# A change to a kernel

A Trainium2 kernel in raw Bass. Each change is traced through the code before it is run; then its result is given, and at the end why.

## The inputs

From the reference program:

~~~python
D_MODEL = 1024
BATCH = 1
SEQ = 256
DEPTH = 2
N_A_LAYERS = DEPTH // 2
N_B_LAYERS = DEPTH - N_A_LAYERS
CHUNK = 128
A_EXPAND = 2
A_WIDTH = A_EXPAND * D_MODEL
A_GROUPS = 16
A_GROUP_DIM = A_WIDTH // A_GROUPS
HEAD_DIM = 64
N_Q_HEADS = D_MODEL // HEAD_DIM
N_KV_HEADS = max(1, N_Q_HEADS // 8)
Q_PER_KV = N_Q_HEADS // N_KV_HEADS
B_WIDTH = N_Q_HEADS * HEAD_DIM
KV_WIDTH = N_KV_HEADS * HEAD_DIM
WINDOW = 128
ROPE_THETA = 10000.0
EPS = 1e-5
DEPTH_2 = 1
N_HEADS_NA = 8
N_HEADS_DIL = 8
D_NA = N_HEADS_NA * HEAD_DIM
D_DIL = N_HEADS_DIL * HEAD_DIM
D_MIX = D_NA + D_DIL
GRID_W = 64
NA_ROWS_MAX = 8
NA_COLS = 16
DIL_CONFIGS = ((128, 1), (512, 4), (2048, 16))
Q_BLOCK = 128
PEER_HEADS = 8
PEER_NKEYS = 128
PEER_N = PEER_NKEYS * PEER_NKEYS
PEER_DKEY = 256
PEER_TOPK = 16
PEER_TOKEN_BLOCK = 128
EPS_2 = 1e-6
_drawn_inputs = setup_inputs
def setup_inputs(seed=0):
    out = dict(first_inputs(seed))
    for name, value in second_inputs(seed + 1).items():
        if name != "x":
            out[name + "_2"] = value
    return out
def setup_inputs(seed=0):
    import zlib
    import numpy as np
    out = dict(_drawn_inputs(seed))
    spreads = {}
    factors = {'a_norm_g': 2.884,
     'a_ln_g': 7.664,
     'a_ln_b': 7.675,
     'a_bs': 3.901,
     'kv_norm_g': 5.844,
     'b_kv': 2.689,
     'b_norm_g': 5.599,
     'b_bq': 6.683,
     'b_sinks': 2.951,
     'norm1_g_2': 3.843,
     'na_rpb_2': 2.723,
     'out_norm_na_g_2': 60.495,
     'out_norm_dil_g_2': 57.524,
     'final_g_2': 22.632,
     'norm2_g_2': 15.012}
    for name, (base, spread) in spreads.items():
        noise = np.random.default_rng([zlib.crc32(name.encode()), seed]).standard_normal(out[name].shape)
        drawn = base * np.exp(spread * noise) if base else spread * noise
        out[name] = __import__('jax').numpy.asarray(drawn.astype(out[name].dtype))
    for name, factor in factors.items():
        out[name] = (out[name] * factor).astype(out[name].dtype)
    return out
~~~

## The kernel

This version passes the check below. Parts that the changes do not touch are left out, as marked.

~~~python
from contextlib import ExitStack
import numpy as np
import concourse.bass as bass
from concourse import mybir
F32 = mybir.dt.float32
F32R = mybir.dt.float32r
F16 = mybir.dt.float16
U32 = mybir.dt.uint32
I32 = mybir.dt.int32
ALU = mybir.AluOpType
ACT = mybir.ActivationFunctionType
AX_X = mybir.AxisListType.X
P = 128
T = 256
NT = T // P
# ... lines 16 to 20 left out
HD = 64
NPAIR = 8
NMOD = 6 * D // P
NK = 128
PH = 8
TOPK = 16
# ... lines 27 to 38 left out
C_WQ = C_COUT + KC
TOP = 24
OWN = 64
TD = T - OWN
ROUNDS = TD // 8
HOT = TOP + ROUNDS
EARLY = NK - 2
C_U = C_WQ + 2 * PH
# ... lines 47 to 49 left out
V_ROW = (C_U + EARLY) * P
assert C_WQ % RING == 2 and (C_U + EARLY) % RING == 0 and LATE % 4 == 0
# ... lines 52 to 56 left out
ROWS = [TOPK // (a + 1) for a in range(TOPK)]
STARTS = [sum(ROWS[:a]) for a in range(TOPK)]
NCAND = sum(ROWS)
GATE_SCALE = 2.0 ** 15
GROUPS = OWN // 4
# ... lines 62 to 73 left out
class Chain:
    def __init__(self, eng, sem):
        self.eng, self.sem, self.n = eng, sem, 0
    def mark(self, ins):
        self.n += 1
        ins.then_inc(self.sem, 1)
        return self.n
    def after(self, n):
        self.eng.wait_ge(self.sem, n)
    def __call__(self, ins):
        self.after(self.mark(ins))
# ... lines 85 to 97 left out
def two_block_kernel(nc, stream, xT, vecs, cI, cB, rows, wsT, adaT, att_bias, skT, spill, out):
    with ExitStack() as ctx:
        def sb(name, shape, dt=F32):
            return ctx.enter_context(nc.sbuf_tensor(name, shape, dt))
        def sem(name):
            return ctx.enter_context(nc.semaphore(name))
# ... lines 104 to 109 left out
        ident, iota = idio[:, 0:P], idio[:, P:2 * P]
# ... lines 111 to 120 left out
        base_hot = nc.lookup_mloc(tmp[3]).addr
        O1 = nc.alloc_sbuf_tensor_at("O1", [P, 8, NK], F32, offset=base_hot)
        O2a = nc.alloc_sbuf_tensor_at("O2a", [P, 4, NK], F16, offset=base_hot + 8 * NK * 4)
        gate_w = nc.alloc_sbuf_tensor_at("gate_w", [P, T], F32, offset=base_hot + 10 * NK * 4)
        O2b = nc.alloc_sbuf_tensor_at("O2b", [P, 2, 4, NK], F16, offset=base_hot + 12 * NK * 4)
        gate_h = gate_w[:, :].bitcast(F16).rearrange("p (t x) -> p t x", x=2)
# ... lines 127 to 132 stand in the diff
        ident_h = own_list("ident_h", 0, [P, P], F16)
        own_i1 = own_list("own_i1", 1, [P, P], F16)
        own_gate = own_list("own_gate", 2, [P, OWN])
        own_row = own_list("own_row", 3, [P, OWN], I32)
# ... lines 137 to 142 stand in the diff
        def at(name, kib, shape, dt=F32):
            off = int(kib * 1024)
            assert off + int(np.prod(shape[1:])) * 4 <= T * NK * 4, name
            return nc.alloc_sbuf_tensor_at(name, shape, dt, offset=base + off)
# ... lines 147 to 184 left out
        on = at("on", 95, [P, NT, P])
# ... lines 186 to 193 left out
        below = at("below", TOP, [P, NT * PH, TOPK, NCAND], I32)
        qt = at("qt", 68, [P, 2, T])
        sc = at("sc", 70, [P, 2, NT, NK])
        v16 = at("v16", 72, [P, NT, 2 * PH, TOPK])
        i16 = at("i16", 74, [P, NT, 2 * PH, TOPK], U32)
        cand = at("cand", 76, [P, NT * PH, NCAND])
        cid = at("cid", 79.5, [P, NT * PH, NCAND])
        best = at("best", 83, [P, NT * PH, TOPK])
# ... lines 202 to 214 stand in the diff
        fgr = at("fgr", 12, [P, D])
        yo = at("yo", 16, [P, NT, D])
        unread = at("unread", 32, [P, NT, D])
# ... lines 218 to 226 left out
        small_rc = small[:, 144:152].rearrange("p (a k) -> p a k", a=2)
        mv = small[:, 152:156]
        rstd, st0, st1 = small[:, 156:158], small[:, 158:160], small[:, 160:162]
# ... lines 230 to 239 stand in the diff
        vec_in, c_in, a_in, b_in, sk_in = sem("vec_in"), sem("c_in"), sem("a_in"), sem("b_in"), sem("sk_in")
        x_in = [sem(f"x_in{i}") for i in range(2)]
        first_in = [sem(f"first_in{i}") for i in range(2)]
# ... lines 243 to 248 left out
            sem("sum_ready"), sem("psn_ready"), sem("m_ready"), sem("root_ready"), sem("r_ready"))
        rt_ready, rtok_ready, add_ready = sem("rt_ready"), sem("rtok_ready"), sem("add_ready")
# ... lines 251 to 257 stand in the diff
        own_gated, own_turned, own_w_ready = sem("own_gated"), sem("own_turned"), sem("own_w_ready")
        fetch_in = [sem(f"fetch_in{i}") for i in range(3)]
# ... lines 260 to 282 left out
        lists_ready, lt_mm, lt_ready, exp_in, exp_ready = (
            sem("lists_ready"), sem("lt_mm"), sem("lt_ready"), sem("exp_in"), sem("exp_ready"))
# ... lines 285 to 301 left out
        def _(sp):
# ... lines 303 to 313 left out
            def half_tiles(i):
                pair, half = i % 4, slice(i // 4 * 512, i // 4 * 512 + 512)
                return stream[C_COUT + 2 * pair:C_COUT + 2 * pair + 2].rearrange("a p n -> p a n")[:, :, half]
            def place(c):
                if C_U + EARLY <= c < C_D:
                    return c + EARLY
                if C_D <= c < C_D + EARLY:
# ... lines 321 to 327 left out
            def row(lo, n):
# ... lines 329 to 336 left out
            sp.dma_start(cb[:, :], row(0, D)).then_inc(c_in, 16)
# ... lines 338 to 344 left out
            for k, loads in enumerate(later):
                for j in range(RING):
                    load(RING * (k + 1) + j)
                    if j == 1:
                        for dst, src, done in loads:
                            sp.dma_start(dst, src).then_inc(done, 16)
# ... lines 351 to 408 left out
        def _(act):
# ... lines 410 to 412 left out
            def load_ada(n, g=None):
                act.wait_ge(ada_used, up(n - 1, g, 2))
                src = adaT[n:n + 1].rearrange("a p n -> p a n") if g is None else ada_pairs[n % 2][:, bass.ds(g + n // 2, 1), :]
                act.dma_start(ada[:, n % 2:n % 2 + 1, :], src).then_inc(ada_in[n % 2], 16)
            def load_bias(m, g=None):
                act.wait_ge(s_ready, up(8 + m - 1, g, 2))
                src = att_bias[m:m + 1].rearrange("a p n -> p a n") if g is None else bias_pairs[m % 2][:, bass.ds(g + m // 2, 1), :]
                act.dma_start(bias[:, m % 2:m % 2 + 1, :], src).then_inc(bias_in[m % 2], 16)
            def hi(c, g=None):
# ... lines 422 to 425 left out
                act.activation(WH[:, slot, :], raw[:, slot, :], ACT.Copy).then_inc(h_done, 1)
# ... lines 427 to 435 left out
            for half, came, done in ((slice(0, CW // 2), first_in, half_high), (slice(CW // 2, CW), raw_in, h_done)):
                for c in range(2):
                    act.wait_ge(came[c], 16)
                    act.activation(WH[:, c, half], raw[:, c, half], ACT.Copy).then_inc(done, 1)
# ... lines 440 to 450 left out
            def v_step(q):
                act.wait_ge(chunk_done, 2 * q + 2)
                for t in range(NT):
                    act.activation(V[:, t, q * T:(q + 1) * T], ps[:, q % 2 * 2 + t, 0:T], ACT.Copy).then_inc(v_out, 1)
# ... lines 455 to 469 left out
            def y_high(n, g=None):
                act.wait_ge(yf_ready, up(n + 1, g, 2))
                act.activation(tiles(YH, n, g, 2), tmp[4 + n % 2][:, :].unsqueeze(1), ACT.Copy).then_inc(yh_ready, 1)
# ... lines 473 to 489 left out
            def sq_gained(n, g=None):
                act.wait_ge(x_ready, up(8 + n + 1, g, 4))
                act.wait_ge(sacc_done, up(8 + 2 * n - 1, g, 8))
                act.activation(tmp[4][:, :].unsqueeze(1), tiles(x, n, g, 4), ACT.Square).then_inc(sq_ready, 1)
# ... lines 494 to 496 left out
            def sq_tile(k, src, ready, value, n, g, per):
# ... lines 498 to 500 left out
                act.activation(tmp[4][:, :].unsqueeze(1), tiles(src, n, g, per), ACT.Square).then_inc(sq_ready, 1)
            def aout_after(n, g=None):
                for i, XH in enumerate((X1H, X2H)):
                    act.wait_ge(xg_ready, up(2 * n + i + 1, g, 4))
                    act.activation(tiles(XH, n, g, 2), tmp[2 * i + n % 2][:, :].unsqueeze(1),
                                   ACT.Copy).then_inc(xh_ready, 1)
# ... lines 507 to 525 left out
            act.activation(R[:, 1, :], ps[:, 7, T:2 * T], ACT.Copy).then_inc(spread_out, 1)
# ... lines 527 to 542 left out
            def pt_out(p, g, blocks):
# ... lines 544 to 546 left out
                for h in range(2):
                    act.activation(pT[:, h, 0:blocks, :].rearrange("p k t -> p (k t)"), ps[:, 6 + h, 0:blocks * P],
                                   ACT.Copy).then_inc(pt_ready, 1)
            def swa_step(m, g=None):
                if m < 8:
                    hi(C_QG + 3 + 2 * m, g)
                    if g is None and m == 2:
                        act.wait_ge(vt_mm, 1)
                        act.activation(vB[:, :, :].rearrange("p t d -> p (t d)"), ps[:, 2, T:2 * T],
                                       ACT.Copy).then_inc(v_ready, 1)
# ... lines 557 to 560 left out
                if g is not None or m >= 3:
                    act.wait_ge(yf_ready, up(AG + m - 2, g, 2))
                    act.activation(tiles(YH, m - 2, g, 2), tmp[4 + (m + 1) % 2][:, :].unsqueeze(1),
                                   ACT.Copy).then_inc(yh_ready, 1)
# ... lines 565 to 587 left out
            def gained_high(n):
                act.wait_ge(xg_ready, 2 * KC + n + 1)
                act.activation(XGH[:, n, 0:T], tmp[n % 2][:, :], ACT.Copy).then_inc(xh_ready, 1)
# ... lines 591 to 605 left out
            def vf_out(n, bank):
                act.wait_ge(chunk_done, v2_chunk(n) + 1)
                act.activation(vF[:, n, :], ps[:, bank, 0:T + 2], ACT.Copy).then_inc(vf_ready, 1)
# ... lines 609 to 639 left out
            def mix_step(m, g=None):
                if m < 8:
# ... lines 642 to 644 left out
                    act.activation(qs[:, m % 2, :], ps[:, m % 2, 0:T], ACT.Copy).then_inc(qt_ready, 1)
# ... lines 646 to 676 left out
            def norm_high(n):
                act.wait_ge(yf_ready, AG + 8 + n + 1)
                act.activation(YH[:, 1 + n, :], gained_out[n], ACT.Copy).then_inc(yh_ready, 1)
            steps(act, mix_step, 8)
            exps(15, None, False)
            for h, turned in enumerate(((pt_first, 1), (pt_mm, 16))):
# ... lines 683 to 685 left out
                act.activation(pT[:, h, 0:4, :].rearrange("p k t -> p (k t)"), ps[:, 6 + h, 0:4 * P],
                               ACT.Copy).then_inc(pt_ready, 1)
# ... lines 688 to 713 left out
            def xtok_out(i, turned):
                act.wait_ge(tr_mm, turned)
                link.mark(act.activation(xtok[:, i // 2, i % 2 * 512:i % 2 * 512 + 512], ps[:, xtok_bank(i), :], ACT.Copy))
# ... lines 717 to 725 left out
            def qt_out(n, g=None):
# ... lines 727 to 729 left out
                act.activation(qt[:, n % 2, :], ps[:, n % 2, 0:T], ACT.Copy).then_inc(qt_ready, 1)
            def sc_out(n, g=None):
# ... lines 732 to 734 left out
                act.activation(sc[:, n % 2, :, :].rearrange("p t n -> p (t n)"), ps[:, 2 + n % 2, 0:T],
                               ACT.Copy).then_inc(sc_ready, 1)
# ... lines 737 to 744 left out
            for i in range(2):
                link.mark(act.activation(g2b[:, i * 512:i * 512 + 512], ps[:, (6, 3)[i], :], ACT.Copy))
# ... lines 747 to 756 left out
            def early_gelu(j, g=None):
                act.wait_ge(chunk_done, up(C_U + j + 1, g, 4))
                act.activation(tiles(A, j, g, 4), ps[:, j % 2:j % 2 + 1, 0:T], ACT.Gelu).then_inc(gelu_ready, 1)
            def early_step(j, g=None):
                hi(C_U + 3 + j, g)
                early_gelu(j, g)
                if g is None and j == 0:
                    sc_out(2 * PH - 1)
# ... lines 765 to 782 stand in the diff
            def hot_second(e):
                o = O2b[:, e % 2, :, :].rearrange("p k n -> p (k n)")
# ... lines 785 to 788 left out
            def gates_out(e):
                act.wait_ge(gate_mm, 2 * e + 2)
                src = ps[:, gate_bank(e):gate_bank(e) + 2, :].rearrange("p b (t n) -> p (b t) n", t=4)
                act.activation(A[:, in_place(e):NK, 8 * e:8 * e + 8].rearrange("p j t -> p t j"),
                               src[:, :, in_place(e):NK], ACT.Copy, scale=1.0 / GATE_SCALE).then_inc(gate_out, 1)
            def gelu_round(m):
                j, n = TOP + m, 8 * (m + 1)
                act.wait_ge(chunk_done, C_U + j + 1)
                act.activation(ps[:, j % 2, 0:n], ps[:, j % 2, 0:n], ACT.Gelu)
# ... lines 798 to 804 stand in the diff
                    hot_second(e + 1)
                gates_out(e)
# ... lines 807 to 809 left out
            def w_high(j):
                if j >= 2 and j < NK - 1:
                    act.wait_ge(chunk_done, C_D + j - 1)
                act.activation(wv_of(j)[:, :, 0], A[:, j, 0:TD], ACT.Copy).then_inc(wh_ready, 1)
            w_high(0)
            w_high(1)
            def up_step(i, g=None):
                tm = tmp[i % 2]
                act.wait_ge(chunk_done, up(C_U + HOT + i + 1, g, 4))
                if g is not None or i >= 2:
                    act.wait_ge(w_ready, up(i - 1, g, 4))
                act.activation(tm[:, :], ps[:, i % 2, T:2 * T], ACT.Copy).then_inc(half_ready, 1)
                hi(C_U + HOT + 3 + i, g)
                act.wait_ge(pre_ready, up(i + 1, g, 4))
                act.activation(tiles(A, HOT + i, g, 4)[:, :, TD:T], tm[:, TD:T].unsqueeze(1), ACT.Gelu)
                act.activation(tm[:, 0:TD], tm[:, 0:TD], ACT.Gelu).then_inc(gelu_ready, 1)
            fours(act, LATE, up_step)
            def own_weights():
                act.wait_ge(own_turned, 1)
                for half in range(2):
                    rows_ = slice(half * OWN, (half + 1) * OWN)
                    act.activation(own_w[rows_, :], ps[rows_, 0, half * OWN:(half + 1) * OWN],
                                   ACT.Copy).then_inc(own_w_ready, 1)
            def own_compare(q):
                o = own_hot[:, 0, :, :].rearrange("p t e -> p (t e)")
                act.wait_ge(own_spread, q + 1)
                if q == 0:
                    act.wait_ge(own_part_ready, 2)
                else:
                    act.wait_ge(own_mm, q - 1)
# ... lines 840 to 845 stand in the diff
                    hi(C_D + 3 + j)
                if 0 <= j - FIRST_PICK < PICKS:
# ... lines 848 to 865 left out
                if j == NK - 4:
                    act.wait_ge(own_added, OWN)
                    act.activation(own_sum[:, :], ps[:, 2:4, :].rearrange("p b n -> p (b n)"),
                                   ACT.Copy).then_inc(own_sum_ready, 1)
            act.wait_ge(token_done, 1)
            act.activation(half_sum[:, 0:512], ps[:, 6, :], ACT.Copy).then_inc(half_sum_ready, 1)
            act.activation(small[:, 167:168], vec[:, 0:1], ACT.Sqrt, scale=0.0).then_inc(act_link, 1)
            def last_square(k, src, dst, ready):
                act.wait_ge(fy_ready, ready)
                act.activation(dst, src, ACT.Square, scale=D ** -0.5, accum_out=fsum[:, k:k + 1]).then_inc(fsum_ready, 1)
# ... lines 876 to 885 left out
            act.activation(yo[:, 1, :], sqf[:, 1, :], ACT.Copy, scale=rstd[:, 0:1]).then_inc(first_out, 1)
# ... lines 887 to 889 left out
        def _(dve):
# ... lines 891 to 911 left out
            def token_root(m):
                dve.wait_ge(root_ready, m)
                link(dve.reciprocal(rstd, st1))
# ... lines 915 to 920 left out
            for half, high, done in ((slice(0, CW // 2), half_high, half_low), (slice(CW // 2, CW), h_done, l_done)):
# ... lines 922 to 981 left out
            def sv_bias(n, g=None):
                dve.wait_ge(sv_mm, up(n + 1, g, 2))
                dve.tensor_tensor(tmp[2 + n % 2][:, :].rearrange("p (c t) -> p c t", c=NT),
                                  ps[:, 4 + n % 2, 0:T].rearrange("p (c t) -> p c t", c=NT),
                                  tiles(bsb, n, g, 2).broadcast_to([P, NT, P]), ALU.add).then_inc(svb_ready, 1)
# ... lines 987 to 1071 left out
            def soft_in(p, g, sinks, between=None):
# ... lines 1073 to 1087 left out
                if not sinks:
                    dve.tensor_reduce(negm, s[:, :, :], AX_X, ALU.min).then_inc(negm_ready, 1)
                    return
                dve.tensor_reduce(negm_h[:, :, 1], s_h[:, :, P:3 * P], AX_X, ALU.min).then_inc(mx_ready, 1)
                dve.tensor_reduce(negm_h[:, :, 0], s_h[:, :, 0:P], AX_X, ALU.min).then_inc(near_ready, 1)
# ... lines 1093 to 1098 left out
                dve.tensor_tensor(dsk.unsqueeze(1), negm.unsqueeze(1), tiles(sinkb, p, g, 2), ALU.add).then_inc(dsk_ready, 1)
            def soft_sum(p, g, sinks):
# ... lines 1101 to 1107 left out
                dve.reciprocal(small_rc[:, par, :], small_den[:, par, :]).then_inc(rc_ready, 1)
# ... lines 1109 to 1321 left out
            dve.tensor_tensor(diags[:, :, :], ident.unsqueeze(1).broadcast_to([P, KC, P]),
                              mod[:, 40:48].unsqueeze(2).broadcast_to([P, KC, P]), ALU.mult).then_inc(diag_ready, 1)
# ... lines 1324 to 1339 left out
            def top16(rows, firsts, bests, places, taken):
                a = [link.mark(dve.max(b[:, 0:8], row)) for row, b in zip(rows, bests)]
                for row, b, place, first in zip(rows, bests, places, a):
                    link.after(first)
                    link.mark(dve.max_index(place[:, 0:8], b[:, 0:8], row))
                c = [taken.mark(dve.match_replace(rest, b[:, 0:8], row, NEG)) for row, rest, b in zip(rows, firsts, bests)]
                d = []
                for rest, b, replaced in zip(firsts, bests, c):
                    taken.after(replaced)
                    d.append(link.mark(dve.max(b[:, 8:16], rest)))
                for rest, b, place, second in zip(firsts, bests, places, d):
                    link.after(second)
                    last = link.mark(dve.max_index(place[:, 8:16], b[:, 8:16], rest))
                return last
            used = Chain(dve, sc_used)
            for n in range(2 * PH):
                dve.wait_ge(sc_ready, n + 1)
                last = top16([sc[:, n % 2, t, :] for t in range(NT)], [sc2[:, t, :] for t in range(NT)],
# ... lines 1358 to 1361 left out
            R16 = NT * PH
            link.mark(dve.tensor_copy(v_second, vr[:, :, 1, :]))
            link(dve.tensor_copy(i_second, ir[:, :, 1, :]))
            steps_ = [(a, a + 1, ROWS[a], STARTS[a]) for a in range(8)] + [(8, TOPK, 1, STARTS[8])]
            for a, b, n, at0 in steps_:
# ... lines 1367 to 1369 left out
                if n > 1:
                    va, ia = va.broadcast_to([P, R16, n]), ia.broadcast_to([P, R16, n])
                elif b - a > 1:
                    vb, ib = vb.broadcast_to([P, R16, b - a]), ib.broadcast_to([P, R16, b - a])
                link.mark(dve.tensor_tensor(cand[:, :, at0:at0 + w], va, vb, ALU.add))
                link.mark(dve.scalar_tensor_tensor(out=cid[:, :, at0:at0 + w], in0=ia, scalar=float(NK), in1=ib,
                                                   op0=ALU.mult, op1=ALU.add))
            link.after(link.n)
            for r in range(1, R16, 2):
                rs = (r - 1, r)
# ... lines 1380 to 1387 stand in the diff
                                          scalar=float(NK * NK), in1=cid[:, :, :], op0=ALU.mult, op1=ALU.add))
            link(dve.tensor_tensor(below[:, :, :, :], cid[:, :, :].unsqueeze(2).broadcast_to([P, R16, TOPK, NCAND]),
                                   place_key.unsqueeze(3).broadcast_to([P, R16, TOPK, NCAND]), ALU.subtract))
            link(dve.tensor_reduce(pos[:, :, :], below[:, :, :, :].bitcast(U32), AX_X, ALU.min))
            link.mark(dve.tensor_scalar(first_u, pos[:, :, :], 7, None, ALU.logical_shift_right))
            link(dve.tensor_scalar(second_u, pos[:, :, :], NK - 1, None, ALU.bitwise_and))
# ... lines 1394 to 1411 stand in the diff
                                     op0=ALU.mult, op1=ALU.subtract).then_inc(gate_low, 1)
            dve.wait_ge(gate_low, 1)
            dve.tensor_copy(gate_l, gate_w[:, :]).then_inc(gate_packed, 1)
            dve.wait_ge(lt_ready, 1)
# ... lines 1416 to 1422 left out
            def product_round(m):
                j, n = TOP + m, 8 * (m + 1)
# ... lines 1425 to 1427 left out
            def hot_first(e, half):
                if e >= 1:
                    dve.wait_ge(gate_mm, 2 * e - 1 + half)
                dve.tensor_tensor(O1[:, 4 * half:4 * half + 4, :], iota4, of_four(i1_l, e, half),
                                  ALU.is_equal).then_inc(eq_ready, 1)
            def hot_gated(e, half):
                o = O1[:, 4 * half:4 * half + 4, :]
                dve.wait_ge(eq_ready, 2 * e + half + 1)
                if e == 0:
                    dve.wait_ge(gate_packed, 1)
                dve.tensor_tensor(o, o, of_four(gate_l, e, half), ALU.mult).then_inc(hot_ready, 1)
# ... lines 1439 to 1453 left out
            dve.wait_ge(l_done, C_U + HOT + 3)
            def w_low(j):
# ... lines 1456 to 1458 left out
                dve.tensor_tensor(wv_of(j)[:, :, 1], A[:, j, 0:TD], wv_of(j)[:, :, 0].bitcast(F32),
# ... lines 1460 to 1462 left out
            def up_step(i, g=None):
                tm = tmp[i % 2]
                dve.wait_ge(half_ready, up(i + 1, g, 4))
                dve.tensor_tensor(tm[:, :], ps[:, i % 2, 0:T], tm[:, :], ALU.add).then_inc(pre_ready, 1)
                lo(C_U + HOT + 3 + i, g)
# ... lines 1468 to 1473 stand in the diff
                if q >= 2:
                    dve.wait_ge(own_mm, q - 1)
                dve.tensor_scalar(own_hot[:, 1, :, :].rearrange("p t e -> p (t e)"), ps[:, 1, :],
# ... lines 1477 to 1483 stand in the diff
                                                    in1=ps[:, 2 + q % 2, t % 4 * P:t % 4 * P + P], op0=ALU.is_equal,
                                                    op1=ALU.mult, accum_out=own_act[:, t:t + 1])
# ... lines 1486 to 1496 left out
            for j in range(NK):
# ... lines 1498 to 1510 left out
                if q == PICKS:
                    dve.wait_ge(own_picked, GROUPS)
                    dve.tensor_tensor(own_dump[:, 0, :].rearrange("p (a t) -> p a t", a=2),
                                      own_act[:, :].unsqueeze(1).broadcast_to([P, 2, OWN]),
                                      own_gate[:, :].unsqueeze(1).broadcast_to([P, 2, OWN]), ALU.mult).then_inc(own_gated, 1)
# ... lines 1516 to 1521 left out
            def last_half(h):
                cols = slice(h * 512, h * 512 + 512)
                dve.wait_ge(token_done, h + 2)
                link(dve.tensor_tensor(ps[:, 4 + h, :], ps[:, 4 + h, :], g2r[:, cols], ALU.mult))
                dve.tensor_tensor(yo[:, 0, cols], ps[:, 4 + h, :], xt2[:, 0, cols], ALU.add).then_inc(fy_ready, 1)
            def last_root(t):
                dve.wait_ge(ln_root, t + 2)
                m, y, p = (ps[:, 2 + t, k:k + 1] for k in range(3))
                link(dve.reciprocal(y, st1[:, t:t + 1]))
# ... lines 1531 to 1535 left out
            last_half(0)
            dve.wait_ge(folded, 1)
            for h in range(2):
# ... lines 1539 to 1547 stand in the diff
            last_root(1)
            dve.wait_ge(ln_r, 3)
            for h in range(2):
# ... lines 1551 to 1554 left out
        def _(pool):
# ... lines 1556 to 1562 left out
            pool.affine_select(out=ws[:, :, :], in_=ws[:, :, :], compare_op=ALU.is_ge, fill=0.0, base=0,
# ... lines 1564 to 1566 left out
            def v_affine(n, g=None):
                if g is not None or n >= 2:
                    pool.wait_ge(sv_mm, up(n - 1, g, 2))
                src = Vg[:, n] if g is None else \
# ... lines 1571 to 1573 left out
                pool.tensor_tensor(dst, src, tiles(lng, n, g, 2).broadcast_to([P, NT, P]), ALU.mult)\
                    .then_inc(vg_ready, 1)
                pool.wait_ge(vg_ready, up(n + 1, g, 2))
                pool.tensor_tensor(dst, dst, tiles(lnb, n, g, 2).broadcast_to([P, NT, P]), ALU.add)\
# ... lines 1578 to 1664 left out
            def pool_low(c, g=None):
                slot = c % RING
                pool.wait_ge(h_done, up(c + 1, g, RING))
# ... lines 1668 to 1683 stand in the diff
                    distance(e + 2)
            pool.wait_ge(gm_ready, ROUNDS)
            pool.wait_ge(prod_ready, ROUNDS)
            pool.memset(fold[:, :], 0.0).then_inc(fold_ready, 1)
            pool.wait_ge(fold_ready, 1)
            for half in range(2):
                own = slice(half * OWN, (half + 1) * OWN)
                pool.tensor_copy(fold[own, 2 * OWN:3 * OWN], ident[own, own]).then_inc(fold_ready, 1)
                pool.wait_ge(fold_ready, 2 + half)
            turns = ident.rearrange("p (m x) -> p m x", x=2)
            pool.tensor_tensor(fold[:, 0:OWN], turns[:, :, 0], turns[:, :, 1], ALU.add).then_inc(fold_ready, 1)
            def fetch(k):
                if k >= 3:
                    pool.wait_ge(own_added, k - 2)
                pool.indirect_dma_start(fetched[k % 3][:, :], None, stream.rearrange("c p n -> (c p) n"),
                                        bass.IndirectOffsetOnAxis(ap=own_row[:, k:k + 1], axis=0)
                                        ).then_inc(fetch_in[k % 3], 16)
            pool.wait_ge(row_in, 32)
            pool.wait_ge(chunk_done, C_D)
            for j in range(NK):
                c = C_D + 3 + j
                if c < NCHUNK and pool_makes(j):
                    pool.wait_ge(l_done, c)
                    pool_low(c)
# ... lines 1708 to 1710 left out
                for k in adds_at(j):
                    if k + 3 < OWN:
# ... lines 1713 to 1717 left out
        def _(pe):
            def product(out_ap, stat, mov, k0=0, first=True, last=True):
                sH, sL, mH, mL = (*stat, *mov)
                for kc in range(KC):
                    for i, (a, b) in enumerate(((sH, mH), (sH, mL), (sL, mH))):
                        mm = pe.matmul(out_ap, a(kc), b(kc), start=(first and kc == 0 and i == 0),
# ... lines 1724 to 1750 left out
            def token_spread(m, bank=7, at0=T):
                pe.wait_ge(r_ready, m)
                for t in range(NT):
                    mm = pe.matmul(ps[:, bank, at0 + t * P:at0 + (t + 1) * P], rstd[:, t:t + 1].broadcast_to([P, P]),
                                   ident, start=True, stop=True)
                mm.then_inc(psn_ready, 1)
            def turn_row(row):
                for t in range(NT):
                    mm = pe.transpose(ps[:, 7, T + t * P:T + (t + 1) * P], row[:, t * P:(t + 1) * P], ident)
# ... lines 1760 to 2121 left out
            def turn_x(i):
                t = i // 2
                for k in range(4):
                    mm = pe.transpose(ps[:, xtok_bank(i), k * P:(k + 1) * P],
                                      x[:, 4 * (i % 2) + k, t * P:(t + 1) * P], ident)
# ... lines 2127 to 2177 left out
            def early_up(j, g=None):
                if g is not None or j >= 2:
                    pe.wait_ge(gelu_ready, up(j - 1, g, 4))
                else:
                    pe.wait_ge(qt_ready, 8 + 2 * PH - 1 + j)
                feature_tile(C_U + j, g, j % 2, X1H, X1L)
# ... lines 2184 to 2198 stand in the diff
                    pe.wait_ge(gm_ready, e - 1)
                    pe.wait_ge(gate_out, e - 1)
                for n in range(8):
                    half, k = n // 4, n % 4
                    if k == 0:
                        pe.wait_ge(hot2_ready[half], e + 1)
                        pe.wait_ge(hot_ready, 2 * e + half + 1)
                    for part in (1, 0):
                        mm = pe.matmul(ps[:, gate_bank(e) + half, k * P:(k + 1) * P], O1[:, n, :].bitcast(F16).rearrange("p (i x) -> p i x", x=2)[:, :, part],
                                       (O2a, O2b[:, e % 2])[half][:, k, :], start=(part == 1), stop=(part == 0))
                    if k == 3:
                        mm.then_inc(gate_mm, 1)
                pe.wait_ge(gelu_ready, TOP + e - 1)
                if e >= 2:
                    pe.wait_ge(prod_ready, e - 1)
                feature_tile(C_U + TOP + e, None, (TOP + e) % 2, X1H, X1L)
            def up_tile(i, g=None):
                c = C_U + HOT + i
# ... lines 2217 to 2230 left out
            def part(j, t, h):
# ... lines 2232 to 2235 left out
                if t == 1:
                    both = w[:, P:TD, :].rearrange("p t x -> p (t x)")
# ... lines 2238 to 2244 left out
            def own_spread_out(q):
# ... lines 2246 to 2249 left out
                for t in range(4 * q, 4 * q + 4):
                    mm = pe.matmul(ps[:, q % 2, t % 4 * P:t % 4 * P + P],
                                   ident_h[:, P - OWN + t:P - OWN + t + 1].broadcast_to([P, P]), own_i1[:, :],
                                   start=True, stop=True)
                mm.then_inc(own_spread, 1)
            def own_values(q):
# ... lines 2256 to 2260 left out
                for t in range(4 * q, 4 * q + 4):
                    mm = pe.matmul(ps[:, 2 + q % 2, t % 4 * P:t % 4 * P + P], own_hot[:, q % 2, t % 4, :],
                                   A[:, :, TD + t], start=True, stop=True)
# ... lines 2264 to 2266 left out
            for j in range(NK - 3):
# ... lines 2268 to 2278 left out
                if j == FIRST_ADD - 1:
                    pe.wait_ge(own_gated, 1)
                    pe.transpose(ps[:, 0, 0:P], own_dump[:, 0, :], ident).then_inc(own_turned, 1)
# ... lines 2282 to 2286 left out
            pe.wait_ge(fold_ready, 4)
# ... lines 2288 to 2301 left out
def _constants():
    ident = np.eye(P, dtype=np.float32)
    iota = np.tile(np.arange(P, dtype=np.float32), (P, 1))
    half = HD // 2
# ... lines 2306 to 2391 left out
~~~

## The check

Each version is built for the chip and then run in the instruction-level simulator with its race detector on. The run must end, and the outputs must be finite and agree with the reference within bounds. A version can fail by a data race, a semaphore race, a deadlock, NaN or inf, wrong values, a read of memory that it has not written, or a refusal by the build. The simulator fills memory that was never written with NaN and refuses most reads of bytes that still belong to an earlier tile.

## Change 1, to the kernel above

~~~diff
--- before.py
+++ after.py
@@ -127,6 +127,9 @@
         assert base_hot + 20 * NK * 4 <= base
         wv_last = nc.alloc_sbuf_tensor_at("wv_last", [P, T, 2], F32R, offset=base_hot)
         own_dump = nc.alloc_sbuf_tensor_at("own_dump", [P, 4, P], F32, offset=base_hot)
+        row_far = nc.alloc_sbuf_tensor_at("row_far", [P, P], F32, offset=base_hot)
+        row_near = nc.alloc_sbuf_tensor_at("row_near", [P, P], F32, offset=base_hot + NK * 4)
+        row_at = nc.alloc_sbuf_tensor_at("row_at", [P, P], I32, offset=base_hot + 2 * NK * 4)
         fold = nc.alloc_sbuf_tensor_at("fold", [P, 3 * OWN], F32, offset=base_hot + 4 * NK * 4)
         def own_list(name, i, shape, dt=F32):
             return nc.alloc_sbuf_tensor_at(name, shape, dt, offset=base_hot + 16 * NK * 4 + i * 256)
@@ -137,6 +140,7 @@
         own_act = own_list("own_act", 4, [P, OWN])
         own_w = own_list("own_w", 5, [P, OWN])
         own_part = own_list("own_part", 6, [P, 2])
+        own_i2 = own_list("own_i2", 7, [P, P], F16)
         base_x1 = nc.lookup_mloc(X1).addr
         fetched = [nc.alloc_sbuf_tensor_at(f"fetched{i}", [P, D], F32, offset=base_x1 + i * D * 4) for i in range(3)]
         own_hot = nc.alloc_sbuf_tensor_at("own_hot", [P, 2, 4, P], F32, offset=base_x1 + 3 * D * 4)
@@ -202,13 +206,10 @@
         pos = at("pos", 84, [P, NT * PH, TOPK], U32)
         i1 = at("i1", 87, [P, NT * PH, TOPK])
         i2 = at("i2", 88, [P, NT * PH, TOPK])
-        row_at = at("row_at", 89, [P, P], I32)
-        row_far = at("row_far", 89.5, [P, P])
         sk = at("sk", 99, [P, 2, NK])
         sc2 = at("sc2", 90, [P, NT, NK])
         g2b = at("g2b", 92, [P, D])
         diags = at("diags", 100, [P, KC, P])
-        zsum = at("zsum", 91.5, [P, NT * PH])
         xtok = at("xtok", 108, [P, NT, D])
         xt2 = at("xt2", 0, [P, NT, D])
         g2r = at("g2r", 8, [P, D])
@@ -230,10 +231,12 @@
         st2, fsum = small[:, 162:163], small[:, 163:166]
         ps = ctx.enter_context(nc.psum_tensor("ps", [P, 8, 512], F32))
         gate_l, i1_l, i2_l = ps[:, 2, 0:T], ps[:, 2, T:2 * T], ps[:, 3, 0:T]
+        own_gate_l = ps[:, 3, T + P - OWN:T + P]
         v_second = ps[:, 4, 0:T].rearrange("p (r k) -> p r k", k=TOPK)
         i_second = ps[:, 4, T:2 * T].rearrange("p (r k) -> p r k", k=TOPK)
         place_key = ps[:, 5, 0:T].rearrange("p (r k) -> p r k", k=TOPK)
         first_u = ps[:, 6, 0:T].bitcast(U32).rearrange("p (r k) -> p r k", k=TOPK)
+        zsum = ps[:, 4, 0:NT * PH]
         second_u = ps[:, 6, T:2 * T].bitcast(U32).rearrange("p (r k) -> p r k", k=TOPK)
         raw_in = [sem(f"raw_in{i}") for i in range(RING)]
         h_done, l_done, chunk_done = sem("h_done"), sem("l_done"), sem("chunk_done")
@@ -251,7 +254,7 @@
         ones_ready, cb_ready = sem("ones_ready"), sem("cb_ready")
         pt_first, spread_out = sem("pt_first"), sem("spread_out")
         gate_high, gate_low, gate_packed = sem("gate_high"), sem("gate_low"), sem("gate_packed")
-        row_made, row_in, fold_ready = sem("row_made"), sem("row_in"), sem("fold_ready")
+        own_kept, row_in, fold_ready = sem("own_kept"), sem("row_in"), sem("fold_ready")
         own_spread, own_near, own_mm, own_picked = (
             sem("own_spread"), sem("own_near"), sem("own_mm"), sem("own_picked"))
         own_hot_ready, own_part_ready = [sem(f"own_hot_ready{i}") for i in range(2)], sem("own_part_ready")
@@ -765,18 +768,17 @@
             fours(act, TOP - 8, early_step)
             act.wait_ge(exp_in, 1)
             act.activation(best[:, :, :], best[:, :, :], ACT.Exp).then_inc(exp_ready, 1)
-            for j in range(TOP - 8, TOP - 2):
+            for j in range(TOP - 8, TOP - 3):
                 early_step(j)
+            act.activation(ident_h[:, :], ident, ACT.Copy)
+            act.wait_ge(lists_ready, 1)
+            act.activation(own_i1[:, :], i1[:, PH:2 * PH, :].rearrange("p h k -> p (h k)"), ACT.Copy)
+            act.activation(own_i2[:, :], i2[:, PH:2 * PH, :].rearrange("p h k -> p (h k)"), ACT.Copy).then_inc(own_kept, 1)
             act.wait_ge(lt_mm, 1)
-            act.activation(own_gate[:, :], gate_l[:, TD:T], ACT.Copy)
             act.activation(gate_h[:, :, 1], gate_l, ACT.Copy, scale=GATE_SCALE).then_inc(gate_high, 1)
+            act.activation(own_gate[:, :], own_gate_l, ACT.Copy)
             act.activation(tmp[2][:, :], i2_l, ACT.Copy).then_inc(lt_ready, 1)
-            act.activation(own_i1[:, :], i1[:, PH:2 * PH, :].rearrange("p h k -> p (h k)"), ACT.Copy)
-            act.activation(ident_h[:, :], ident, ACT.Copy)
-            act.wait_ge(row_made, 1)
-            for half in range(2):
-                act.dma_start(own_row[half * OWN:(half + 1) * OWN, :],
-                              row_at[P - OWN:P, half * OWN:(half + 1) * OWN]).then_inc(row_in, 16)
+            early_step(TOP - 3)
             early_step(TOP - 2)
             hi(C_U + 3 + TOP - 1)
             act.wait_ge(spill_done, 32)
@@ -798,7 +800,6 @@
                 act.activation(A[:, j, n:T], ps[:, j % 2, n:T], ACT.Gelu).then_inc(gelu_ready, 1)
             hot_second(0)
             early_gelu(TOP - 1)
-            act.wait_ge(row_in, 32)
             for e in range(ROUNDS):
                 hi(C_U + TOP + 3 + e)
                 if e + 1 < ROUNDS:
@@ -840,6 +841,10 @@
                 act.activation(o, ps[:, 0, :], ACT.Square, bias=own_part[:, 1:2]).then_inc(own_near, 1)
                 act.wait_ge(own_near, q // 2 + 1)
                 act.activation(o, o, ACT.Relu, bias=ones[:, 0:1], scale=-1.0).then_inc(own_hot_ready[0], 1)
+            act.wait_ge(own_part_ready, 1)
+            for half in range(2):
+                act.dma_start(own_row[half * OWN:(half + 1) * OWN, :],
+                              row_at[P - OWN:P, half * OWN:(half + 1) * OWN]).then_inc(row_in, 16)
             last_row = D + 3 * AW + P + 32
             for j in range(NK):
                 if C_D + 3 + j < NCHUNK:
@@ -1380,8 +1385,8 @@
                 last = top16([cand[:, k, :] for k in rs], [sc2[:, k % 2, 0:NCAND] for k in rs],
                              [best[:, k, :] for k in rs], [pos[:, k, :] for k in rs], link)
             link.after(last)
-            link(dve.tensor_copy(zsum[:, :], best[:, :, 0]))
-            dve.tensor_tensor(best[:, :, :], best[:, :, :], zsum[:, :].unsqueeze(2).broadcast_to([P, R16, TOPK]),
+            link(dve.tensor_copy(zsum, best[:, :, 0]))
+            dve.tensor_tensor(best[:, :, :], best[:, :, :], zsum.unsqueeze(2).broadcast_to([P, R16, TOPK]),
                               ALU.subtract).then_inc(exp_in, 1)
             link.mark(dve.tensor_scalar(place_key, pos[:, :, :], float(NK * NK), None, ALU.mult))
             link(dve.scalar_tensor_tensor(out=cid[:, :, :], in0=iota[:, 0:NCAND].unsqueeze(1).broadcast_to([P, R16, NCAND]),
@@ -1394,18 +1399,10 @@
             link.mark(dve.tensor_copy(i1[:, :, :], first_u))
             link(dve.tensor_copy(i2[:, :, :], second_u))
             dve.wait_ge(exp_ready, 1)
-            link(dve.tensor_reduce(zsum[:, :], best[:, :, :], AX_X, ALU.add))
-            link(dve.reciprocal(zsum[:, :], zsum[:, :]))
-            dve.tensor_tensor(best[:, :, :], best[:, :, :], zsum[:, :].unsqueeze(2).broadcast_to([P, R16, TOPK]),
+            link(dve.tensor_reduce(zsum, best[:, :, :], AX_X, ALU.add))
+            link(dve.reciprocal(zsum, zsum))
+            dve.tensor_tensor(best[:, :, :], best[:, :, :], zsum.unsqueeze(2).broadcast_to([P, R16, TOPK]),
                               ALU.mult).then_inc(lists_ready, 1)
-            i1_own, i2_own = (a[:, PH:2 * PH, :].rearrange("p h k -> p (h k)") for a in (i1, i2))
-            link.mark(dve.tensor_scalar(row_far[:, :], i2_own, float(EARLY), 2.0 * P, ALU.is_ge, ALU.mult))
-            link(dve.scalar_tensor_tensor(out=sc2[:, 1, :], in0=i2_own, scalar=float(P), in1=i1_own, op0=ALU.mult, op1=ALU.add))
-            dve.scalar_tensor_tensor(out=row_at[:, :], in0=sc2[:, 1, :], scalar=float(V_ROW), in1=row_far[:, :],
-                                     op0=ALU.add, op1=ALU.add).then_inc(row_made, 1)
-            dve.tensor_tensor_reduce(sc2[:, 0, :], ident, iota, 1.0, 0.0, ALU.mult, ALU.add, own_part[:, 0:1]).then_inc(own_part_ready, 1)
-            dve.wait_ge(own_part_ready, 1)
-            dve.tensor_scalar(own_part[:, 1:2], own_part[:, 0:1], -1.0, None, ALU.mult).then_inc(own_part_ready, 1)
             dve.wait_ge(lt_mm, 1)
             dve.wait_ge(gate_high, 1)
             dve.scalar_tensor_tensor(out=gate_h[:, :, 0], in0=gate_l, scalar=GATE_SCALE, in1=gate_h[:, :, 1],
@@ -1468,6 +1465,16 @@
                 dve.wait_ge(gelu_ready, up(HOT + i + 1, g, 4))
                 a = tiles(A, HOT + i, g, 4)[:, :, 0:TD]
                 dve.tensor_tensor(a, tm[:, 0:TD].unsqueeze(1), a, ALU.mult).then_inc(w_ready, 1)
+            dve.wait_ge(own_kept, 1)
+            link.mark(dve.tensor_scalar(row_far[:, :], own_i2[:, :], float(EARLY), 2.0 * P, ALU.is_ge, ALU.mult))
+            link(dve.scalar_tensor_tensor(out=row_near[:, :], in0=own_i2[:, :], scalar=float(P), in1=own_i1[:, :],
+                                          op0=ALU.mult, op1=ALU.add))
+            link(dve.scalar_tensor_tensor(out=row_at[:, :], in0=row_near[:, :], scalar=float(V_ROW), in1=row_far[:, :],
+                                          op0=ALU.add, op1=ALU.add))
+            dve.tensor_tensor_reduce(row_far[:, :], ident, iota, 1.0, 0.0, ALU.mult, ALU.add,
+                                     own_part[:, 0:1]).then_inc(own_part_ready, 1)
+            dve.wait_ge(own_part_ready, 1)
+            dve.tensor_scalar(own_part[:, 1:2], own_part[:, 0:1], -1.0, None, ALU.mult).then_inc(own_part_ready, 1)
             fours(dve, LATE, up_step)
             def own_compare(q):
                 dve.wait_ge(own_spread, q + 1)
@@ -1477,7 +1484,9 @@
                                   own_part[:, 0:1], None, ALU.is_equal).then_inc(own_hot_ready[1], 1)
             def own_pick(q):
                 dve.wait_ge(own_mm, q + 1)
-                if q >= 1:
+                if q == 0:
+                    dve.wait_ge(row_in, 32)
+                else:
                     dve.wait_ge(own_picked, q)
                 for t in range(4 * q, 4 * q + 4):
                     pick = dve.scalar_tensor_tensor(out=own_dump[:, t % 4, :], in0=iota, scalar=tmp[2][:, TD + t:TD + t + 1],
@@ -1539,9 +1548,9 @@
                 link.mark(gained(h))
             link.after(link.n)
             dve.tensor_tensor(yo[:, 1, :], yo[:, 1, :], xt2[:, 1, :], ALU.add).then_inc(fy_ready, 1)
+            last_half(1)
             dve.wait_ge(fsum_ready, 2)
             dve.tensor_scalar(ps[:, 2, 0:1], fsum[:, 0:1], EPS_B, None, ALU.add).then_inc(ln_m, 1)
-            last_half(1)
             last_root(0)
             dve.wait_ge(fsum_ready, 3)
             dve.tensor_scalar(ps[:, 3, 0:1], fsum[:, 1:2], fsum[:, 2:3], EPS_B, ALU.add, ALU.add).then_inc(ln_m, 1)
@@ -1668,16 +1677,17 @@
                 pool.tensor_tensor(WL[:, slot, :], raw[:, slot, :], WH[:, slot, :].bitcast(F32),
                                    ALU.subtract).then_inc(l_done, 1)
             fours(pool, 2 * PH + TOP - 4, lambda n, g=None: pool_low(C_WQ + 3 + n, g))
-            for n in range(3):
-                pool_low(C_U + TOP - 1 + n)
-            pool.wait_ge(lt_ready, 1)
+            pool_low(C_U + TOP - 1)
             def distance(e):
                 if e >= 2:
                     pool.wait_ge(gate_mm, 2 * e - 2)
                 pool.tensor_tensor(O2b[:, e % 2, :, :], iota4, of_four(tmp[2], e, 1), ALU.subtract).then_inc(dist_ready, 1)
+            pool.wait_ge(lt_ready, 1)
             distance(0)
+            pool_low(C_U + TOP)
+            distance(1)
+            pool_low(C_U + TOP + 1)
             pool_low(C_U + TOP + 2)
-            distance(1)
             for e in range(ROUNDS):
                 pool_low(C_U + TOP + 3 + e)
                 if e + 2 < ROUNDS:
@@ -2184,15 +2194,15 @@
                 if g is None and j == 0:
                     key_scores(2 * PH - 1)
             fours(pe, TOP - 4, early_up)
-            for j in range(TOP - 4, TOP - 2):
-                early_up(j)
+            early_up(TOP - 4)
+            def turn_list(out_ap, src, t):
+                return pe.transpose(out_ap, src[:, t * PH:(t + 1) * PH, :].rearrange("p h k -> p (h k)"), ident)
             pe.wait_ge(lists_ready, 1)
             for row, src in ((gate_l, best), (i1_l, i1), (i2_l, i2)):
                 for t in range(NT):
-                    mm = pe.transpose(row[:, t * P:(t + 1) * P],
-                                      src[:, t * PH:(t + 1) * PH, :].rearrange("p h k -> p (h k)"), ident)
-            mm.then_inc(lt_mm, 1)
-            for j in range(TOP - 2, TOP):
+                    turn_list(row[:, t * P:(t + 1) * P], src, t)
+            turn_list(ps[:, 3, T:T + P], best, NT - 1).then_inc(lt_mm, 1)
+            for j in range(TOP - 3, TOP):
                 early_up(j)
             for e in range(ROUNDS):
                 if e >= 2:
~~~

### Trace

1. Hunks in order.
 - row_far, row_near and row_at get bytes 0, 512 and 1024 from base_hot. own_i2 takes list slot 7.
 - row_at, row_far and zsum leave the `at` area. zsum becomes `ps[:, 4, 0:16]`, and own_gate_l is `ps[:, 3, 320:384]`. Semaphore row_made becomes own_kept.
 - ACT: the list copies move before early_step(TOP-3), own_gate is read from bank 3, and the row DMAs move after the up loop.
 - DVE: zsum goes to PSUM, the row arithmetic moves before `fours(dve, LATE, up_step)`, own_pick(0) waits for row_in, and last_half(1) moves earlier.
 - Pool: distances come earlier among the pool_low calls.
 - PE: turns come after early_up(TOP-4), plus a seventh transpose.

2. Layout. O1 fills 0..4096, O2a starts at 4096, gate_w is 5120..6144, O2b is 6144..8192, and the lists start at 8192. Slot 7 is 8192+1792 = 9984, with 128 F16 = 256 bytes, so it ends at 10240 = 20*NK*4. That is exactly the asserted bound below base. row_* end at 1536, and fold starts at 2048. Which earlier tensor lay at 9984 is in left-out lines; the block up to 10240 was already claimed by the assertion.

3. zsum in bank 4. Does it overwrite a live v_second? v_second feeds cand, and `link.after(link.n)` precedes top16; the zsum copy comes after `link.after(last)`. cid's i_second is in the upper half and is dead too. The subtract takes best from SBUF and zsum from PSUM: one PSUM tensor, where the Trainium skill's PSUM page warns that a second is read as zeros. Reduce and reciprocal write fp32, which is legal. The rewrite of zsum by tensor_reduce follows exp_ready, which follows exp_in on the subtract.
 Bank 4 against PE: the early tiles use banks 0 and 1, the turns 2 and 3. Gate matmuls come after PE's `wait_ge(lists_ready, 1)`, whose increment sits on zsum's last reader. Closed.

4. Turned lists. `src[:, t*PH:(t+1)*PH, :]` with t=1 puts tokens 128..255 in `ps[:, 3, 256:384]`. Tokens 192..255 are columns 64..127 of it, so 320..384, equal to own_gate_l and to the old `gate_l[:, 192:256]`. lt_mm sits on this last transpose; matmuls complete in program order, so all seven are done. fp32 output matches the bank's dtype, and no accumulation group is open in bank 3 among printed lines.
 Bank conflict? After gate_high, ACT reads bank 3 (own_gate_l, i2_l) while DVE reads gate_l in bank 2. i1_l is read by DVE in bank 2 only, after lt_ready. PE is in banks 0 and 1. Different banks throughout.

5. ACT copies. own_i1 and own_i2 read i1 and i2 after lists_ready 1; DVE made both with `link` waits before it, so they are written. ident_h is a constant copy. The A area holds i1 at 87 KiB, and gates_out overwrites it, but only after its wait on gate_mm, whose matmuls need DVE's work behind lt_ready, raised by an ACT instruction after the list copies, and PE's turns precede lt_mm. The removed row_in wait had protected row_at at 89 KiB from gates_out; row_at no longer lives there, so nothing remains for it to protect.

6. Deadlock around the turns, TOP=24. PE runs tiles 0..19, then 20, then waits lists_ready. ACT runs steps 0..15, exp, then 16..20; step 20 needs chunk_done C_U+21, which is tile 20. lists_ready needs only DVE and exp_ready. ACT then waits lt_mm, for which PE needs nothing more. PE tile 21 needs gelu_ready 20, tile 22 needs 21 (step 20), tile 23 needs 22, from ACT step 21 after lt_ready. ACT step 22 needs tile 22. No cycle.

7. Pool. The loop of 36 ends at C_WQ+38 = C_U+22, then C_U+23, whose high half is ACT step 20's `hi(C_U+3+20)`, issued before the lists. PE through tile 23 thus has its lows before Pool waits lt_ready. C_U+24 and C_U+25 use hi of steps 21 and 22; C_U+26 uses the printed `hi(C_U + 3 + TOP - 1)`. distance(0) and distance(1) write different O2b halves, with tmp[2] complete by lt_ready. ACT's hot_second(1) needs only distance(1). Increments keep their order, 1 then 2.

8. Row arithmetic on O1's bytes. Can DVE write row_far while PE still reads O1[0..2] of round 23? own_kept alone proves nothing about it. product_round(23) multiplies columns 0..191 of the gates, so it needs gates_out(23), whose ACT stream waits gate_mm 48. Its wait line is left out. Independently, w_high(0) follows gates_out(23) on ACT, and w_low takes `wv_of(j)[:, :, 0]` from it. The printed `dve.wait_ge(l_done, C_U + HOT + 3)` alone would fall short. The data already consumed by DVE closes this.
 Pool's fold is disjoint.

9. Values. own_i1 and own_i2 are at most 127, exact in F16. row_near = i2*128+i1 is at most 16383; V_ROW and 256 for i2 >= 126 are added as before. DVE's wait own_kept 1 covers own_i2 and the earlier own_i1 on ACT's strict FIFO. row_far and row_near are waited by the second link, row_at by the third. Then tensor_tensor_reduce overwrites row_far after its reader finished. own_part_ready goes 1, 2, with its wait between. The DMA's wait for 1 therefore implies row_at is complete.

10. DMA. ACT issues both after the up loop, before its j loop. DVE has already raised own_part_ready, so no cycle. own_row halves are disjoint; Pool's fetch waits row_in 32, the full count of two. own_dump covers 0..2048 and would overwrite row_at at 1024; own_pick(0) has `dve.wait_ge(row_in, 32)`, and later q follow on DVE. During up_step only tmp[0] and tmp[1] are written, so row_at at the bytes of tmp[4] is undisturbed. ACT's own_compare still waits own_part_ready 2.

11. Tail. last_half(1) needs token_done 3 and uses bank 5, g2r, xt2. fy_ready still rises 1, 2, 3 from half 0, tile 1, half 1. Does any step towards token_done 3 need ln_m 2? Previously ln_m came just before this wait. PE's final lines are left out, but nothing printed for token_done takes a norm result. ACT's fy_ready 3 merely comes sooner, and ln_m follows after fsum_ready 2, which rests on earlier squares.

12. Weighing. No printed line leads to a failure. The riskiest new access is row_at under own_dump, closed by own_pick(0)'s row_in wait; next is row_far over O1, closed by ACT's gate_mm wait ahead of the gates and w_high data that DVE consumes. What remains uncertain is the former owner of slot 7 and the left-out PE tail. The forecast is a pass.

Verdict before the run: it passes the check (chance of passing: 86 in 100).

### Result

The version passed the check. It also gave the right result on a Trainium2 chip.

## Why change 1 passed

A near version failed with a data race:

~~~text
RaceCondition: Single-core race (core 0)
WRITE(own_dump_54) without proper synchronization with prior op READ(row_at_57) that updates row_in to 16, but this WRITE only waited on row_in >= 0. The prior op is SDMA packets on HWDGE queue of Activation (qActDynamicHW) engines 0,1,2,3,4,5,6,7,8,9,10,11,12,13,14,15 (#61 on engine 0).
Prior Instruction I-2310 : ACT DMACopy wait:S[own_part_ready]>=1 out=[dt.int32@own_row_62_set:[[64, 64], [1, 64]]] in=[dt.int32@row_at_57_set+8192:[[128, 64], [1, 64]]] queue=qActDynamicHW mode=Copy oob_is_err=True cce_op=AluOpType.bypass single_packet=False ant_dge_precooked=False  update:S[row_in]+=16
[cut]
~~~

From that version to this one:

~~~diff
--- before.py
+++ after.py
@@ -1485,5 +1485,7 @@
             def own_pick(q):
                 dve.wait_ge(own_mm, q + 1)
-                if q >= 1:
+                if q == 0:
+                    dve.wait_ge(row_in, 32)
+                else:
                     dve.wait_ge(own_picked, q)
                 for t in range(4 * q, 4 * q + 4):
~~~

The weak place is the reuse of the bytes at `base_hot`. `own_dump` is `[P, 4, P]` F32 and covers bytes 0 to 2048 from there. `row_at` now takes 1024 to 1536, which is exactly the slice `own_dump[:, 2, :]` that `own_pick(0)` writes at t = 2. ACT's two DMAs read `row_at` to fill `own_row`. They are issued before ACT's `for j in range(NK)` loop and complete on their own time.

`own_mm`, on which `own_pick(0)` also waits, counts PE products and says nothing about those DMAs. The line that orders them is `dve.wait_ge(row_in, 32)` under `if q == 0`. It asks for the full 16 of each of the two DMAs, and later groups follow on DVE.

The near version lacks only this branch. Its message names the pair: the write of `own_dump_54` against the read of `row_at_57` by I-2310, whose update takes `row_in` to 16, with the write having waited only for `row_in >= 0`.

The rule is in the code's overlap of addresses and in the Trainium skill's page on DMA: only the full completion increment means that all of a DMA's data has landed, and in this kernel that increment is what orders the write of `own_dump` behind the two DMAs. The base kernel needed no such wait in `own_pick`, because `row_at` lay at 89 KiB of the `at` area, away from `own_dump`. There `act.wait_ge(row_in, 32)` stood before the gate rounds.

The trace in hindsight. The forecast was right. Step 10 decided it: it placed `own_dump` over `row_at` at byte 1024 and closed the pair with the wait for 32, the full count of two DMAs. Step 8 rested on left-out lines: the wait in `product_round` and the calls of `w_low` ahead of the row arithmetic are not printed. Steps 2 and 11 left the former owner of the bytes at 9984 and PE's tail open. The pass settles these doubts for the simulator, and the chip run gave the right result.

To carry over. When a small buffer that a DMA reads is moved into bytes that a later scratch tile also covers, compare the byte ranges and check that the scratch tile's first writer waits for the full completion count of every DMA that reads the buffer.
